# A change to a kernel

A Trainium2 kernel in raw Bass. Each change is traced through the code before it is run; then its result is given, and at the end why.

## The inputs

From the reference program:

~~~python
D_MODEL = 1024
BATCH = 1
SEQ = 256
DEPTH = 1
N_MEM = 256
ATTN_HEADS = 8
ATTN_HEAD_DIM = D_MODEL // 16
DILATED_PATTERNS = ((128, 1), (512, 4), (2048, 16))
RET_HEADS = 4
RET_QK_DIM = D_MODEL // 16
RET_V_DIM = D_MODEL // 8
RET_CHUNK = 128
RET_BASE_EXP = 5
ATTN_WIDTH = ATTN_HEADS * ATTN_HEAD_DIM
RET_QK_WIDTH = RET_HEADS * RET_QK_DIM
RET_V_WIDTH = RET_HEADS * RET_V_DIM
MIX_WIDTH = ATTN_WIDTH + RET_V_WIDTH
IN_PROJ_COLS = 3 * ATTN_WIDTH + 2 * RET_QK_WIDTH + 2 * RET_V_WIDTH
MEM_HEADS = 4
MEM_HEAD_DIM = D_MODEL // MEM_HEADS
N_GROUPS = 4
EXPERTS_PER_GROUP = 8
N_EXPERTS = N_GROUPS * EXPERTS_PER_GROUP
EXPERT_TOP_K = 2
EXPERT_FF = D_MODEL // 2
MOE_BLOCK = 128
NORM_EPS = 1e-6
GN_EPS = 1e-5
NEG_INF = -1e30
DEPTH_2 = 2
HEAD_DIM = 64
BLK = 128
GRID_W = 64
WIN_HEADS = 4
WIN_KV_HEADS = 2
WINDOW = 128
MLA_HEADS = 4
MLA_Q_RANK = 256
MLA_KV_RANK = 128
MLA_NOPE = 64
MLA_ROPE = 32
MLA_V = 64
AX_HEADS = 4
AX_KV_HEADS = 2
DIFF_HEADS = 4
DIFF_QK = 32
def setup_inputs(seed=0):
    out = dict(first_inputs(seed))
    for name, value in second_inputs(seed + 1).items():
        if name != "x":
            out[name + "_2"] = value
    return out
def setup_inputs(seed=0):
    import zlib
    import numpy as np
    out = dict(_drawn_inputs(seed))
    spreads = {}
    factors = {'attn_q_norm_w': 2.729,
     'mem_q_norm_w': 3.449,
     'mem_k_norm_w': 3.367,
     'win_sink_2': 8.0,
     'mla_q_norm_2': 8.0,
     'mla_kv_norm_2': 8.0,
     'ax_q_norm_2': 8.0,
     'ax_k_norm_2': 8.0,
     'diff_subln_2': 8.0}
    for name, (base, spread) in spreads.items():
        noise = np.random.default_rng([zlib.crc32(name.encode()), seed]).standard_normal(out[name].shape)
        drawn = base * np.exp(spread * noise) if base else spread * noise
        out[name] = jnp.asarray(drawn.astype(out[name].dtype))
    for name, factor in factors.items():
        out[name] = (out[name] * factor).astype(out[name].dtype)
    return out
~~~

## The kernel

This version passes the check below. Parts that the changes do not touch are left out, as marked.

~~~python
from contextlib import ExitStack
import numpy as np
import concourse.bass as bass
from concourse import mybir
F32 = mybir.dt.float32
F32R = mybir.dt.float32r
I32 = mybir.dt.int32
ALU = mybir.AluOpType
ACT = mybir.ActivationFunctionType
X = mybir.AxisListType.X
P = 128
S = 256
NT = S // P
D = 1024
KD = D // P
CH = 2048
# ... lines 17 to 23 left out
NE, EG, NG = 32, 8, 4
# ... lines 25 to 30 left out
DFF = 2816
FT = DFF // P
# ... lines 33 to 52 left out
        self.eng, self.sem, self.n, self.base = eng, sem, 0, 0
# ... lines 54 to 65 left out
def build(nc, d_x, d_mem, d_w1, d_we, d_wf, d_w2, d_cT1, d_row1, d_wr, d_cT2, d_row2, d_ln, d_tab, d_bias, d_out):
    ctx = ExitStack()
    with ctx:
        here = [16640]
        def at(name, offset, shape, dt=F32):
            return nc.alloc_sbuf_tensor_at(name, shape, dt, offset=offset)
# ... lines 72 to 83 left out
        before = sb("before", [P, P])
# ... lines 85 to 98 left out
        gcol = sb("gcol", [P, 3 * LAYERS, 2, KD])
        last_turn = sb("last_turn", [P, 1], I32)
        last_pair_at = sb("last_pair_at", [P, 1], I32)
        work = here[0]
        assert work + 59680 + 6144 <= nc.sbuf_usable_end, (work, nc.sbuf_usable_end)
        slot = [ring[:, s * CH:(s + 1) * CH] for s in range(SLOTS)]
        slot += [at(f"more{i}", offset, [P, CH])[:]
                 for i, offset in enumerate((bias_at, bias_at + 4 * CH, work + 32768, work + 32768 + 4 * CH))]
        ring_r = at("ring_r", 16640, [P, SLOTS * CH], F32R)
        slot_r = [ring_r[:, s * CH:(s + 1) * CH] for s in range(SLOTS)]
        xTh = at("xTh", xT_at, [P, KD, S], F32R)
        xTl0 = at("xTl0", work + 45056, [P, KD, S], F32R)
        xTl1 = at("xTl1", work + 24576, [P, KD, S], F32R)
        mTh = at("mTh", 16640 + 10 * 4 * CH, [P, KD, S], F32R)
        mTl = at("mTl", 16640 + 11 * 4 * CH, [P, KD, S], F32R)
        high1 = [slot_r[SLOTS1][:], slot_r[SLOTS1 + 1][:]]
        xTh2 = at("xTh2", work + 36864, [P, KD, S], F32R)
        high2 = [[at("high2_0", xT_at, [P, CH], F32R)[:], at("high2_1", work + 28672, [P, CH], F32R)[:]],
                 [at("high3_0", work + 36864, [P, CH], F32R)[:], at("high3_1", work + 12288, [P, CH], F32R)[:]]]
        proj = at("proj", work, [P, NT, PROJ1])
        xn = at("xn", work, [P, NT, D])
        mq = at("mq", work + 8192, [P, NT, D])
        qkT = at("qkT", work + 24576, [P, 12, S])
        mqT = at("mqT", work + 24576, [P, KD, S])
        mkT = at("mkT", work + 36864, [P, KD, S])
        mkv = at("mkv", work + 45056, [P, MH, NT, MD])
        cat = at("cat", work + 53248, [P, NT, D])
        memt = at("memt", work + 53248, [P, NT, D])
        squared = at("squared", work + 4096, [P, D])
        keys_squared = at("keys_squared", work + 16384, [P, MH, NT, MD])
        tmp = at("tmp", work + 61440, [P, D])
        dec = xT[:, 0:4, :].rearrange("p (b t) s -> p b t s", b=2)
        pT_at = xT[:, 4:8, :].rearrange("p (b t) s -> p b t s", b=2)
        xg = at("xg", work + 8192, [P, KD, P])
        yg = at("yg", work + 12288, [P, D])
        oh = at("oh", work + 16384, [P, NT, TEAM, CAP])
        ohg = at("ohg", work + 17408, [P, NT, TEAM, CAP])
        sT = at("sT", work + 18432, [P, S])
        hmid = at("hmid", work + 19456, [P, 2, P])
        hact = at("hact", work + 20480, [P, 2, P])
        hTe = at("hTe", work + 21504, [P, 2, P])
        route = at("route", work + 22528, [P, 5, NT, NE])
        chosen = at("chosen", work + 24576, [P, NT, NE])[:]
        gates = at("gates", work + 24832, [P, NT, NE])[:]
        ranks = at("ranks", work + 25088, [P, NT, NE])[:]
        whu = [at("whu0", work, [P, CH], F32R), at("whu1", work + 28672, [P, CH], F32R)]
        whd = [at("whd0", work + 8192, [P, D], F32R), at("whd1", work + 36864, [P, D], F32R)]
        wlu = [at("wlu0", work + 53248, [P, CH], F32R), at("wlu1", work + 45056, [P, CH], F32R)]
# ... lines 147 to 152 stand in the diff
        sg = at("sg", bias_at + 4096, [P, 2, S])
        hf = at("hf", bias_at + 6144, [P, 2, S])
        ln = at("ln", bias_at + 8192, [P, 2, D])
        proj2 = at("proj2", work, [P, NT, PROJ2])
        qkT2 = at("qkT2", work + 17664, [P, 18, S])
        cT = at("cT", work + 36096, [P, 3, S])
        qm = at("qm", work + 39168, [P, NT, BH, BQ])
        km = at("km", work + 42240, [P, NT, BH, BQ])
        vm = at("vm", work + 45312, [P, NT, BH, 64])
        cat2 = at("cat2", work + 47360, [P, NT, D])
        lg2 = at("lg2", work + 55552, [P, 2, NT, S + 1])
        tmp2 = at("tmp2", work + 59680, [P, 1536])
        lg1 = at("lg1", work + 61440, [P, 2, NT, S])
        bank = [ctx.enter_context(nc.psum_tensor(f"bank{i}", [P, 512], F32)) for i in range(8)]
        def sem(name):
            return ctx.enter_context(nc.semaphore(name))
        first_in = sem("first_in")
        consts_in = sem("consts_in")
        x_in = [sem(f"x_in{i}") for i in range(NT)]
        mem_in = sem("mem_in")
        xb_ok = sem("xb_ok")
        xa_ok = sem("xa_ok")
        mu_ok = sem("mu_ok")
        ksq = sem("ksq")
        ks_ok = sem("ks_ok")
        mq_bk = sem("mq_bk")
        bias_in = sem("bias_in")
        ln_in = sem("ln_in")
        row_in = sem("row_in")
        d_land = [sem(f"d_land{i}") for i in range(SLOTS)]
        e_land = [sem(f"e_land{i}") for i in range(ESLOTS)]
        dh_ok = sem("dh_ok")
        dlv_ok = sem("dlv_ok")
        dlp_ok = sem("dlp_ok")
        th_ok = sem("th_ok")
        f_land = [sem(f"f_land{i}") for i in range(2)]
        out_done = sem("out_done")
        d_used = sem("d_used")
        e_used = sem("e_used")
        dve_step = sem("dve_step")
        act_step = sem("act_step")
        sumsq = sem("sumsq")
        var_ok = sem("var_ok")
        pow_ok = sem("pow_ok")
        pool_step = sem("pool_step")
        xn_ok = sem("xn_ok")
        t_src = sem("t_src")
        t_ps = sem("t_ps")
        t_out = sem("t_out")
        den_a = sem("den_a")
        den_v = sem("den_v")
        sc_ps = sem("sc_ps")
        lg_ok = sem("lg_ok")
        ex_ok = sem("ex_ok")
        pt_ps = sem("pt_ps")
        pt_ok = sem("pt_ok")
        pv_ps = sem("pv_ps")
        o_ok = sem("o_ok")
        rs_ps = sem("rs_ps")
        rd_in = sem("rd_in")
        rd_ok = sem("rd_ok")
        rp_ok = sem("rp_ok")
        rv_ps = sem("rv_ps")
        ro_ok = sem("ro_ok")
        lgam = sem("lgam")
        gate_ok = sem("gate_ok")
        r_ps = sem("r_ps")
        r_ok = sem("r_ok")
        r_ex = sem("r_ex")
        n_ok = sem("n_ok")
        m_oh = sem("m_oh")
        m_ga = sem("m_ga")
        m_xg = sem("m_xg")
        m_st = sem("m_st")
        m_sT = sem("m_sT")
        m_sg = sem("m_sg")
        m_h = sem("m_h")
        m_hp = sem("m_hp")
        m_hT = sem("m_hT")
        m_yA = sem("m_yA")
        m_yV = sem("m_yV")
        m_sc = sem("m_sc")
        x_ok = sem("x_ok")
        x0_ok = sem("x0_ok")
        half_ok = sem("half_ok")
        sq_a = sem("sq_a")
        xh_ok = sem("xh_ok")
        wh_ok = sem("wh_ok")
# ... lines 241 to 246 stand in the diff
        ta_out = sem("ta_out")
        mla_ps = sem("mla_ps")
        hi_go = sem("hi_go")
        lam_in = sem("lam_in")
        lam_ex = sem("lam_ex")
        block = ctx.enter_context(nc.Block())
        dve_loop = sem("dve_loop")
        rope_ok = sem("rope_ok")
        ax_ok = sem("ax_ok")
        kv_ok = sem("kv_ok")
        f_hv = sem("f_hv")
        rows_in = sem("rows_in")
        gcol_ps = sem("gcol_ps")
        gcol_ok = sem("gcol_ok")
        f_bk = sem("f_bk")
        w_bk = sem("w_bk")
        m_bk = sem("m_bk")
        xc_ok = sem("xc_ok")
        xf_ok = sem("xf_ok")
        xp_ok = sem("xp_ok")
        pre_ok = sem("pre_ok")
        z_ok = sem("z_ok")
        ss, rs = small[:, 0:2], small[:, 4:6]
        rs_sq, rsm = small[:, 2:4], small[:, 6:8]
        ssk = small[:, 236:244].rearrange("p (h t) -> p h t", t=NT)
        rsk = small[:, 244:252].rearrange("p (h t) -> p h t", t=NT)
        ssq = small[:, 8:40].rearrange("p (t h) -> p t h", t=NT)
        rsq = small[:, 40:72].rearrange("p (t h) -> p t h", t=NT)
        nmax = small[:, 72:76].rearrange("p (b t) -> p b t", b=2)
        den = small[:, 76:80].rearrange("p (b t) -> p b t", b=2)
        rden = small[:, 80:84].rearrange("p (b t) -> p b t", b=2)
        lgm = small[:, 84:92]
        lt = small[:, 92:132].rearrange("p (a h) -> p a h", h=8)
        bn = small[:, 132:156].rearrange("p (t c k) -> p t c k", t=NT, c=2)
        mean = small[:, 156:160].rearrange("p (t k) -> p t k", t=NT)
        lam2 = small[:, 160:162]
        nlam = small[:, 162:164]
        nrd = small[:, 164:168].rearrange("p (b t) -> p b t", b=2)
        gs = small[:, 168:232]
        nmean, nmr = small[:, 232:233], small[:, 233:234]
        def tok(i):
            return slice(i * P, (i + 1) * P)
        class Unit:
            def __init__(self, q, k, v, scale, out, bias=None, sink=None, half=None):
                self.q, self.k, self.v, self.scale, self.out = q, k, v, scale, out
                self.bias, self.sink, self.half = bias, sink, half
# ... lines 293 to 345 left out
        last_tile = {(v + RING0) % FSLOTS: v for v in range(FT)}
# ... lines 347 to 349 left out
        last_dense = {s: c for c, s in enumerate(dense_slot)}
# ... lines 351 to 411 left out
        def act_high_T(act, run, weights=None):
            for j in range(4):
                act.wait_ge(t_ps, run.t + (j + 1))
                if weights is None:
# ... lines 416 to 422 left out
        def dve_low_T(dve, run, dst, weights=None):
            for j in range(4):
                dve.wait_ge(th_ok, run.th + (j + 1))
                if weights is None:
# ... lines 427 to 433 left out
                ins.then_inc(t_out, 1)
# ... lines 435 to 447 left out
        for n_c, (e, c) in enumerate(TEAM_CHUNKS):
# ... lines 449 to 456 left out
        def pe_moe(pe, tokens):
            pe.wait_ge(t_out, 38)
# ... lines 459 to 476 left out
            for b in range(4):
                ins = pe.matmul(bank[b][:], zeros[:, 0:P], zeros[:], start=True, stop=False, skip_group_check=True)
            ins.then_inc(m_sc, 1)
            with pe.Fori(0, last_pair + 1) as pair:
                for t in range(2):
# ... lines 482 to 496 left out
                    for e, part in TEAM_ORDER:
                        if part == "u":
                            for c in range(4):
# ... lines 500 to 502 left out
                                for kk in range(2):
                                    k = 2 * c + kk
                                    for q in range(4):
                                        ins = pe.matmul(bank[4 + e % 2][q * CAP:(q + 1) * CAP, 0:2 * P],
                                                        xg[:, k, e * CAP:(e + 1) * CAP], w[:, kk, q],
                                                        start=(k == 0), stop=(k == KD - 1), skip_group_check=True)
# ... lines 509 to 519 left out
                        for c in range(2):
# ... lines 521 to 523 left out
                            for kk in range(2):
                                k = 2 * c + kk
                                for q in range(4):
                                    ins = pe.matmul(bank[6][q * CAP:(q + 1) * CAP, 0:2 * P],
                                                    hTe[:, e % 2, k * CAP:(k + 1) * CAP], w[:, kk, q],
                                                    start=(k == 0), stop=(k == 3), skip_group_check=True)
# ... lines 530 to 533 left out
                    for i in range(NT):
                        for c in range(2):
                            ins = pe.matmul(bank[2 * i + c][:], sT[:, tok(i)], yg[:, c * 512:(c + 1) * 512],
                                            start=False, stop=False, skip_group_check=True)
# ... lines 538 to 543 left out
        def act_moe(act, st):
# ... lines 545 to 565 left out
            def silu(it, e):
                act.wait_ge(e_used, it * 24 + LAST[e, "u"])
                act.activation(hact[:, e % 2], bank[4 + e % 2][:, 0:P], ACT.Silu).then_inc(m_sg, 1)
# ... lines 569 to 590 left out
        def dve_moe(dve, st):
            for j in (1, 3):
                dve.wait_ge(t_ps, 34 + j + 1)
                dve.tensor_tensor(xT[:, 2 * j:2 * j + 2, :], bank[T_MO[j]][:].rearrange("p (b s) -> p b s", b=2),
                                  bc(colw[:, 8, 2 * j:2 * j + 2], S), ALU.mult).then_inc(t_out, 2)
# ... lines 596 to 609 left out
            def first_max(top, key_, vals, order, n, onehot):
                st.link(dve.tensor_reduce(top, vals, X, ALU.max))
                st.link(dve.tensor_tensor(key_, vals, bc(top, n), ALU.is_equal))
                st.link(dve.tensor_tensor(key_, key_, order, ALU.mult))
                st.link(dve.tensor_reduce(top_k, key_, X, ALU.max))
# ... lines 615 to 617 left out
            st.link(dve.tensor_scalar(gkey, gkey, -1.0, -NEG, ALU.add, ALU.mult))
            em4 = em.rearrange("p t (g e) -> p t g e", g=NG)
            st.link(dve.tensor_tensor(em4, el.rearrange("p t (g e) -> p t g e", g=NG), bc(gkey, EG), ALU.add))
            first_max(v1, key, em, desc_e, NE, first)
            st.link(dve.scalar_tensor_tensor(em, first, NEG, em, ALU.mult, ALU.add))
            first_max(v2, key, em, desc_e, NE, second)
            dve.tensor_tensor(gs[:, 8:10], v2, v1, ALU.subtract).then_inc(r_ok, 1)
            st.then(dve.tensor_tensor(chosen, first, second, ALU.add))
            st.sync()
            dve.wait_ge(r_ex, 1)
            dve.tensor_reduce(ggate, gd, X, ALU.add).then_inc(r_ok, 1)
            dve.wait_ge(r_ok, 2)
            st.then(dve.tensor_scalar(p1, gs[:, 8:10], 1.0, None, ALU.add))
# ... lines 631 to 636 left out
            st.then(dve.tensor_tensor(gates, gates, key, ALU.add))
            dve.wait_ge(r_ps, 2)
            rank = bank[1][:, 0:2 * NE].rearrange("p (t n) -> p t n", t=NT)
            st.link(dve.scalar_tensor_tensor(ranks, rank, 1.0, chosen, ALU.add, ALU.mult))
            st.link(dve.tensor_scalar(ranks, ranks, -1.0, None, ALU.add))
            st.link(dve.tensor_reduce(gs[:, 46:47], bank[1][:, 2 * NE:3 * NE], X, ALU.max))
            st.link(dve.tensor_scalar(gs[:, 48:56], iota[:, 0:S:CAP], gs[:, 46:47], float(TEAMS), ALU.is_lt, ALU.mult))
            st.link(dve.tensor_reduce(gs[:, 47:48], gs[:, 48:56], X, ALU.add))
            dve.tensor_scalar(last_turn[:], gs[:, 47:48], -1.0, None, ALU.add).then_inc(n_ok, 1)
            dve.tensor_scalar(last_pair_at[:], gs[:, 47:48], 0.5, -1.0, ALU.mult, ALU.add).then_inc(n_ok, 1)
# ... lines 647 to 682 left out
            for i in range(NT):
                for c in range(2):
# ... lines 685 to 688 left out
                    ins = dve.tensor_tensor(x[:, i, c * 512:(c + 1) * 512], bank[2 * i + c][:],
                                            x[:, i, c * 512:(c + 1) * 512], ALU.add)
# ... lines 691 to 693 left out
        FFN_W = 2 * FT
# ... lines 695 to 702 left out
        def layer_loads(sp, last_pair):
            for p in range(2):
                sp.sem_inc(f_land[p], 16)
            for l in range(LAYERS):
                for f in range(2):
                    g = l * 2 + f
                    def tile(v, p):
                        sp.wait_ge(f_land[p], (g * (FT // 2) + v // 2 + 1) * 16)
                        sp.dma_start(ring[:, ring_tile(v):ring_tile(v) + FTW], d_wf[g * FT + v]).then_inc(f_land[p], 16)
# ... lines 712 to 720 left out
                    with sp.Fori(FSLOTS // 2, FT // 2) as i:
                        for p in range(2):
                            sp.wait_ge(wl_ok, i * 4 + (g * FFN_W + 2 * p + FFN_W + 2 - 2 * FSLOTS))
                            sp.wait_ge(f_land[p], (i + (g * (FT // 2) + 1)) * 16)
                            sp.dma_start(ring[:, bass.ds(ring_tile(i * 2 + p), FTW)],
                                         d_wf[i * 2 + (g * FT + p)]).then_inc(f_land[p], 16)
# ... lines 727 to 734 left out
        def ffn_high(act, g, t, p, down):
            dst, first = (whd[p], 2 * D) if down else (whu[p], 0)
            act.activation(dst[:], ring[:, bass.ds(ring_tile(t) + first, D if down else 2 * D)], ACT.Copy).then_inc(wh_ok, 1)
        def ffn_low(eng, t, p, down, done):
            src, dst, first = (whd[p], wld[p], 2 * D) if down else (whu[p], wlu[p], 0)
            eng.tensor_tensor(dst[:], ring[:, bass.ds(ring_tile(t) + first, D if down else 2 * D)], src[:].bitcast(F32),
                              ALU.subtract).then_inc(done, 1)
        def ffn_low_pieces(eng, t, p, done):
            for c0 in range(0, 2 * D, 512):
                ins = eng.tensor_tensor(wlu[p][:, c0:c0 + 512], ring[:, ring_tile(t) + c0:ring_tile(t) + c0 + 512],
                                        whu[p][:, c0:c0 + 512].bitcast(F32), ALU.subtract)
            ins.then_inc(done, 1)
        def tile_landed(act, g, half, p):
            act.wait_ge(f_land[p], (half + (g * (FT // 2) + 2)) * 16)
# ... lines 749 to 754 left out
        def act_high_down(act, g):
            if g >= 1:
                act.wait_ge(f_dn, g * (FT + 1))
# ... lines 758 to 765 left out
        def pool_affine(pool, st, j, after):
# ... lines 767 to 769 left out
            for i in range(NT):
                for c in range(2):
                    cols = slice(c * 512, (c + 1) * 512)
                    st.then(pool.tensor_tensor(x[:, i, cols], x[:, i, cols], ln[:, 0, cols], ALU.mult))
            st.sync()
            for i in range(NT):
                for c in range(2):
                    cols = slice(c * 512, (c + 1) * 512)
                    ins = pool.tensor_tensor(x[:, i, cols], x[:, i, cols], ln[:, 1, cols], ALU.add)
                    if i + c < 2:
                        st.then(ins)
            st.sync()
            ins.then_inc(xp_ok, 1)
        NORM_T = [l * T2 + T1 + t for l in range(LAYERS) for t in (4, T2 - 4, T2)]
        def clear_sums(pe):
            for b in range(4):
                ins = pe.matmul(bank[b][:], zeros[:, 0:P], zeros[:], start=True, stop=False, skip_group_check=True)
            ins.then_inc(f_dn, 1)
        def pe_norm_T(pe, j, tb, clear=False):
            pe_keep(pe, 7, 12)
            for i in range(NT):
                for b in range(KD):
                    if i == 0 and b == 0:
                        pe.wait_ge(x0_ok, 4 + j)
                    if i == 1 and b == 0:
                        pe.wait_ge(pow_ok, POW1 + j // 3 * POW2 + (2, 6, 8)[j % 3])
                        if clear:
                            clear_sums(pe)
                        else:
                            pe_keep(pe, 0, 4)
                        pe.wait_ge(xc_ok, j + 1)
                    if i == 1 and b == KD // 2:
                        pe.wait_ge(x_ok, 4 + j)
                    ins = pe.transpose(bank[4 + b // 2][:, (b % 2) * S + i * P:(b % 2) * S + (i + 1) * P],
                                       x[:, i, b * P:(b + 1) * P], ident[:])
                    if i == NT - 1 and b % 2 == 1:
                        ins.then_inc(t_ps, 1)
        def pe_ffn(pe, l, f):
            g = l * 2 + f
            tb = l * T2 + (T1 + (0 if f == 0 else T2 - 4))
            if g == 0:
                pe_tiles_T(pe, x, tb, (x0_ok, 3), (x_ok, 3), keep=4)
                clear_sums(pe)
            else:
                pe_norm_T(pe, l * 3 + (f - 1 if f == 0 else 1), tb, clear=True)
            xb = 4 * (g + (g + 1) // 2)
            def up(t, p):
                pe.wait_ge(wl_ok, t * 2 + (g * FFN_W + FFN_W + 1))
# ... lines 818 to 826 stand in the diff
                if g == 0:
                    pe.wait_ge(t_out, tb + 1)
                for low_x in (False, True):
                    for m in range(2):
                        for k in range(KD):
                            if m == 0 and k % 2 == 0:
                                if low_x:
                                    pe.wait_ge(t_out, tb + (k // 2 + 1))
                                else:
# ... lines 836 to 843 stand in the diff
                for v, w in ((hh, whd), (hl, whd), (hh, wld)):
                    ins = pe.matmul(bank[b][:], v[p][:, tok(b // 2)], w[p][:, b % 2 * 512:(b % 2 + 1) * 512],
                                    start=False, stop=False, skip_group_check=True)
                if done is not None:
                    ins.then_inc(done, 1)
                return ins
            def down_ready(t):
                pe.wait_ge(f_h, t + (g * FT + 1))
                pe.wait_ge(wl_ok, t * 2 + (g * FFN_W + FFN_W + 2))
            def down(t, p):
                down_ready(t)
                for i in range(NT):
                    for v, w in ((hh, whd), (hl, whd), (hh, wld)):
                        for c in range(2):
                            ins = pe.matmul(bank[2 * i + c][:], v[p][:, tok(i)], w[p][:, c * 512:(c + 1) * 512],
                                            start=False, stop=False, skip_group_check=True)
                ins.then_inc(f_dn, 1)
            up_first()
            with pe.Fori(0, FT // 2 - 1) as i:
                for p in range(2):
                    up(i * 2 + (p + 1), 1 - p)
                    down(i * 2 + p, p)
            up(FT - 1, 1)
            down_ready(FT - 2)
            for b in range(3):
                down_into(FT - 2, 0, b)
            down_ready(FT - 1)
            for b in range(3):
                down_into(FT - 1, 1, b, f_bk)
            down_into(FT - 2, 0, 3, f_dn)
            down_into(FT - 1, 1, 3, f_dn)
        def act_ffn(act, st, l, f):
            g = l * 2 + f
            tb = l * T2 + (T1 + (0 if f == 0 else T2 - 4))
            if g == 0:
                act_second(act, 0)
                for j in range(4):
                    act.wait_ge(t_ps, tb + (j + 1))
                    act.activation(xh[:, 2 * j:2 * j + 2].rearrange("p k s -> p (k s)"), bank[4 + j][:], ACT.Copy)\
                       .then_inc(xh_ok, 1)
                act_high_down(act, 0)
# ... lines 885 to 892 stand in the diff
                for p in range(2):
                    silu(i * 2 + p, p)
                    down_free(i * 2 + p)
                    ffn_high(act, g, i * 2 + (p + 1), 1 - p, True)
                    tile_landed(act, g, i + 1, p)
                    ffn_high(act, g, i * 2 + (p + 2), p, False)
            j = l * 3 + 2 * f
            if j > 0:
                act.wait_ge(xp_ok, j)
            load_ln(act, j)
            if f == 0:
                act_high(act, run2(l, 0), 0)
            silu(FT - 2, 0)
            down_free(FT - 2)
            ffn_high(act, g, FT - 1, 1, True)
            if f == 1 and l < LAYERS - 1:
                act_first(act, g + 1)
            silu(FT - 1, 1)
            if f == 1 and l < LAYERS - 1:
                act_second(act, g + 1)
                act_high_down(act, g + 1)
                act_norm(act, st, l * 3 + 2)
        def dve_ffn(dve, st, l, f):
            g = l * 2 + f
            tb = l * T2 + (T1 + (0 if f == 0 else T2 - 4))
            if g == 0:
                for j in range(4):
                    dve.wait_ge(t_ps, tb + (j + 1))
                    dve.wait_ge(xh_ok, j + 1)
                    dve.tensor_tensor(xl[:, 2 * j:2 * j + 2].rearrange("p k s -> p (k s)"), bank[4 + j][:],
                                      xh[:, 2 * j:2 * j + 2].rearrange("p k s -> p (k s)").bitcast(F32),
                                      ALU.subtract).then_inc(t_out, 1)
            else:
                dve_norm_T(dve, l * 3 + (f - 1 if f == 0 else 1), xh)
            dve.wait_ge(wh_ok, g * FFN_W + 3)
            ffn_low(dve, 0, 0, True, wl_ok)
            dve.wait_ge(pre_ok, g + 1)
            dve.memset(small[:, 234:235], 0.0).then_inc(wl_ok, 1)
            def low(t, p, down):
# ... lines 932 to 942 stand in the diff
                    hidden(i * 2 + p, p)
                    low(i * 2 + (p + 1), 1 - p, True)
                    low(i * 2 + (p + 2), p, False)
            hidden(FT - 2, 0)
            low(FT - 1, 1, True)
            if f == 1 and l < LAYERS - 1:
                dve_first(dve, g + 1)
            hidden(FT - 1, 1)
        def load_ln(act, j):
            act.dma_start(ln[:].rearrange("p a d -> p (a d)"), d_ln[j]).then_inc(ln_in, 16)
        def norm_sums(dve, st, j, scale, waits, between=None):
            st.sync()
            if j > 0:
                dve.wait_ge(xp_ok, j)
            for b in range(4):
                i, c = b // 2, b % 2
                part = x[:, i, c * 512:(c + 1) * 512]
                dve.wait_ge(*waits[b])
                st.link(dve.scalar_tensor_tensor(part, part, ALPHA / scale, bank[b][:], ALU.mult, ALU.add))
                st.then(dve.bn_stats(bn[:, i, c], part))
                if c == 1:
                    st.sync()
                    st.link(dve.bn_aggr(mean[:, i], bn[:, i].rearrange("p c k -> p (c k)")))
                    if i == 0:
                        st.then(dve.tensor_scalar(nmean, mean[:, 0, 0:1], -1.0, None, ALU.mult))
                        st.sync()
                    dve.tensor_scalar(rs[:, i:i + 1], mean[:, i, 1:2], 1.0, EPS2 / scale ** 2, ALU.mult, ALU.add)\
                       .then_inc(var_ok, 1)
        def norm_pow(j):
            return POW1 + j // 3 * POW2 + (1, 5, 7)[j % 3]
        def layer_norm(dve, st, j, scale, waits):
            norm_sums(dve, st, j, scale, waits)
            dve.wait_ge(pow_ok, norm_pow(j) + 1)
            for c in range(2):
                part = x[:, 1, c * 512:(c + 1) * 512]
                dve.tensor_scalar(part, part, mean[:, 1, 0:1], rs[:, 1:2], ALU.subtract, ALU.mult)\
                   .then_inc((xc_ok, x_ok)[c], 1)
        def act_norm(act, st, j):
            act.wait_ge(pow_ok, norm_pow(j))
            st.link(act.activation(nmr, nmean, ACT.Copy, scale=rs[:, 0:1]))
            act.activation(x[:, 0], x[:, 0], ACT.Identity, bias=nmr, scale=rs[:, 0:1]).then_inc(x0_ok, 1)
        def act_norm_T(act, j, tb):
            act.wait_ge(gcol_ok, 1)
            for k in range(KD):
                if k % 2 == 0:
                    act.wait_ge(t_ps, tb + (k // 2 + 1))
# ... lines 989 to 992 left out
        def dve_norm_T(dve, j, high, paired=False):
# ... lines 994 to 998 left out
            def rest(q):
                dve.wait_ge(xh_ok, j * 4 + 4 + q + 1)
                dve.tensor_tensor(pair(xl, q), pair(xf, q), pair(high, q).bitcast(F32), ALU.subtract).then_inc(t_out, 1)
# ... lines 1002 to 1010 left out
        def last_norm(dve, st, j, scale, waits):
# ... lines 1012 to 1016 left out
            for i in range(NT):
                dve.wait_ge(pow_ok, norm_pow(j) + i)
                dve.scalar_tensor_tensor(x[:, i], x[:, i], rs[:, i:i + 1], ln[:, 1], ALU.mult, ALU.add)\
# ... lines 1020 to 1024 left out
        def pe_layers(pe, tokens):
            for l in range(LAYERS):
# ... lines 1027 to 1029 left out
                for n in range(3):
# ... lines 1031 to 1033 left out
                    pe_part(pe, run2(l, 0), n, xTh2, xl, n, *((tb, None, l * 12 + 5) if n == 0 else ()))
                pe.wait_ge(den_a, l * 3 + (DENA1 + 2))
                pe.wait_ge(den_v, l * 3 + (DENV1 + 2))
                def group(n, b):
                    for h, c in enumerate(QK_COLS[2 * n:2 * n + 2]):
# ... lines 1039 to 1041 left out
                def latents(blocks, b):
                    for h, c in enumerate(blocks):
# ... lines 1044 to 1060 left out
                def between(u):
# ... lines 1062 to 1065 left out
                    if u == 1:
                        pe.wait_ge(t_out, tb + 7)
                        latents((2,), 6)
                    if u == 2:
                        pe.wait_ge(d_land[s], landed)
                        pe.wait_ge(t_out, tb + 9)
# ... lines 1072 to 1089 left out
                    if 9 <= u < 13:
                        j = u - 9
                        pe.wait_ge(t_out, tb + 10 + j)
# ... lines 1093 to 1097 left out
                def before_scores(u):
                    if u in QK_READY:
                        pe.wait_ge(t_out, tb + QK_READY[u])
                pe.wait_ge(ta_out, l + 1)
                pe.wait_ge(t_out, tb + 6)
# ... lines 1103 to 1110 left out
                pe_part(pe, run2(l, 1), 0, xTh, xl, 0, tb + 15, w_bk)
                pe_ffn(pe, l, 1)
        def act_layers(act, st):
            for l in range(LAYERS):
# ... lines 1115 to 1125 left out
                evac_a = [lambda n=n, width=width: evac_act(act, n, l * 4 + (HALF1 + n + 1), proj2[:, 0, n * D:n * D + width], width)
                          for n, width in enumerate((D, D, W3))]
# ... lines 1128 to 1160 left out
        def dve_layers(dve, st):
            for l in range(LAYERS):
# ... lines 1163 to 1166 left out
                layer_norm(dve, st, l * 3, 0.5, [(f_bk, l * 6 + b + 1) for b in range(3)] + [(f_dn, (l * 2 + 1) * (FT + 1))])
# ... lines 1168 to 1172 left out
                dve.tensor_reduce(lam2, prod, X, ALU.add).then_inc(lam_in, 1)
                def squares():
                    dve.wait_ge(den_a, l * 3 + (DENA1 + 1))
                    dve.wait_ge(den_v, l * 3 + (DENV1 + 1))
                    for i in range(NT):
# ... lines 1178 to 1180 left out
                        st.then(dve.tensor_reduce(ssq[:, i, 0:1], lat[:, 0:QW], X, ALU.add))
                        st.then(dve.tensor_reduce(ssq[:, i, 1:2], lat[:, QW:384], X, ALU.add))
                        st.link(dve.tensor_reduce(ssq[:, i, 2:8], ax.rearrange("p (h d) -> p h d", h=6), X, ALU.add))
                    for a, b, width in ((0, 1, QW), (1, 2, KVW), (2, 8, 64)):
                        ins = dve.tensor_scalar(rsq[:, :, a:b], ssq[:, :, a:b], 1.0 / width, EPS2, ALU.mult, ALU.add)
# ... lines 1186 to 1213 left out
                stream(project, run, 2,
                       [lambda n=n, width=width: evac_dve(dve, n, used + PART2[n + 1],
                                                          proj2[:, 1, n * D:n * D + width], width)
                        for n, width in enumerate((D, D, W3))])
                def group(n, b, inc=1, scale=1.0):
                    dve.wait_ge(t_ps, tb + (n + 5 if n < 3 else n + 7))
                    dve.tensor_scalar(qkT2[:, 2 * n:2 * n + 2].rearrange("p k s -> p (k s)"), bank[b][:], scale, None,
                                      ALU.mult).then_inc(t_out, inc)
                def latents(first, n, b, at_t):
                    dve.wait_ge(t_ps, at_t)
                    dve.tensor_tensor(cT[:, first:first + n], bank[b][:, 0:n * S].rearrange("p (b s) -> p b s", b=n),
                                      bc(colw2[:, KD + first:KD + first + n], S), ALU.mult).then_inc(t_out, 1)
# ... lines 1226 to 1232 left out
                def between(u):
# ... lines 1234 to 1249 left out
                    if 9 <= u < 13:
# ... lines 1251 to 1253 left out
                        dve.tensor_scalar(qkT2[0:BQ, at_b:at_b + 2, :],
                                          bank[7 - j % 2][0:BQ].rearrange("p (b s) -> p b s", b=2),
                                          (BQ ** -0.5, 1.0)[j % 2], None, ALU.mult).then_inc(t_out, 1)
                    if u == DIFF_DONE + 1:
# ... lines 1258 to 1260 left out
                        st.link(dve.tensor_reduce(ssq[:, :, 0:4], sq.rearrange("p t (h d) -> p t h d", h=4), X, ALU.add))
                        dve.tensor_scalar(rsq[:, :, 0:4], ssq[:, :, 0:4], 1.0 / 64, EPS2, ALU.mult, ALU.add).then_inc(var_ok, 1)
# ... lines 1263 to 1273 left out
                dve_low_T(dve, run, xl, colw2[:, 0:KD])
# ... lines 1275 to 1280 left out
                waits = [(f_bk, l * 6 + 3 + b + 1) for b in range(3)] + [(f_dn, (l * 2 + 2) * (FT + 1))]
                (layer_norm if l < LAYERS - 1 else last_norm)(dve, st, l * 3 + 2, 0.5, waits)
        def pool_layers(pool, st):
            def rotate(x1, x2, cos, sin, y1, y2, t):
# ... lines 1285 to 1289 left out
                return pool.tensor_tensor(y2, t[2], t[3], ALU.add)
# ... lines 1291 to 1296 left out
            for l in range(LAYERS):
# ... lines 1298 to 1308 left out
                pool_affine(pool, st, l * 3, (t_out, tb + 4))
# ... lines 1310 to 1434 left out
        def pe_T(pe, srcs, base, rows=P):
            for j in range(0, len(srcs), 2):
                n = j // 2
                if n >= 4:
                    pe.wait_ge(t_out, base + (n - 3))
                for b, src in enumerate(srcs[j:j + 2]):
# ... lines 1441 to 1443 left out
        def pe_tiles_T(pe, src, base, wait0, wait1, keep=16):
            pe_keep(pe, 7, keep)
            for i, (ready, value) in enumerate((wait0, wait1)):
# ... lines 1447 to 1452 left out
        def pe_part(pe, run, part, xh, xl, n, tb=None, banks=None, tops=None):
# ... lines 1454 to 1457 left out
            for c in range(first, end):
                split = tops is not None and c == first
                if split:
                    pe.wait_ge(xh_ok, tops)
                elif tb is not None:
                    pe.wait_ge(t_out, tb + (c - first + 1))
# ... lines 1464 to 1470 left out
                def products(kk, i, columns, passes=range(3)):
                    k = (c - first) * per + kk
                    for m in passes:
                        v, w = ((xh, wh), (xh, wl), (xl, wh))[m]
# ... lines 1475 to 1480 left out
                if split:
                    for passes in ((0, 1), (2,)):
                        if passes == (2,):
                            pe.wait_ge(t_out, tb + 1)
# ... lines 1485 to 1491 left out
                else:
                    for i in range(NT):
                        for c0 in halves:
                            for kk in range(per):
                                ins = products(kk, i, [c0])
                            if c0 < halves[-1]:
                                if banks is not None:
# ... lines 1499 to 1508 left out
        def pe_dense1(pe, n0, banks, xl, chunks=range(4), tb=None, staggered=True):
            for c in chunks:
                n = n0 + c
                if tb is not None:
                    pe.wait_ge(t_out, tb + c + 1)
                pe.wait_ge(*low_at(n))
                wh, wl = (w.rearrange("p (k n) -> p k n", k=2) for w in (high1[n % 2], slot_r[n % SLOTS1]))
                def products(kk, i, columns):
                    k = 2 * c + kk
                    for m, (v, w) in enumerate(((xTh, wh), (xTh, wl), (xl, wh))):
# ... lines 1519 to 1536 left out
        def pe_mem(pe, n, b, halves=range(NT)):
            pe.wait_ge(*low_at(n))
            wh, wl = (w.rearrange("p (k n) -> p k n", k=KD) for w in (high1[n % 2], slot_r[n % SLOTS1]))
            for i in halves:
                for k in range(KD):
                    for m, (v, w) in enumerate(((mTh, wh), (mTh, wl), (mTl, wh))):
# ... lines 1543 to 1555 left out
        def pe_pair_T(pe, srcs, b):
            for h, src in enumerate(srcs):
# ... lines 1558 to 1560 left out
        def act_high_pair(act, t, b, dst, j, weights):
            act.wait_ge(t_ps, t)
            for h in range(2):
                k = 2 * j + h
                ins = act.activation(dst[:, k], bank[b][:, h * S:(h + 1) * S], ACT.Copy,
                                     scale=1.0 if weights is None else weights[:, k:k + 1])
            ins.then_inc(th_ok, 1)
        def dve_low_pair(dve, th, b, high, dst, j, weights):
            dve.wait_ge(th_ok, th)
            for h in range(2):
                k = 2 * j + h
                ins = dve.scalar_tensor_tensor(dst[:, k], bank[b][:, h * S:(h + 1) * S],
                                               1.0 if weights is None else weights[:, k:k + 1],
                                               high[:, k].bitcast(F32), ALU.mult, ALU.subtract)
            ins.then_inc(t_out, 1)
# ... lines 1576 to 1594 left out
        def dve_key_T(dve, h):
            dve.wait_ge(t_ps, 27 + h)
            dve.tensor_tensor(mkT[:, 2 * h:2 * h + 2, :], bank[KEY_T[h]][:].rearrange("p (b s) -> p b s", b=2),
                              bc(colw[:, 2, 2 * h:2 * h + 2], S), ALU.mult).then_inc(t_out, 1)
# ... lines 1599 to 1615 left out
        def dve_T(dve, dst, nblocks, base, weights=None, rows=P):
            for j in range(0, nblocks, 2):
# ... lines 1618 to 1620 left out
                if weights is None:
# ... lines 1622 to 1624 left out
                ins.then_inc(t_out, 1)
        def pe_keep(pe, b, n):
            for _ in range(n):
                pe.matmul(bank[b][:], zeros[:, 0:P], zeros[:], start=True, stop=True, skip_group_check=True)
# ... lines 1629 to 1678 left out
        def act_units(act, units, lg, n0, old=0, between=None):
            for u, unit in enumerate(units):
# ... lines 1681 to 1686 left out
                for i in range(NT):
                    if unit.bias is None:
                        src, dst, scale = bank[b][:, i * S:(i + 1) * S], lg[:, b, i, 0:S], unit.scale
                    else:
                        w = S + (unit.sink is not None)
# ... lines 1692 to 1702 left out
        def dve_logits(dve, st, u, n, unit, lg, old):
# ... lines 1704 to 1709 left out
            if unit.bias is None:
                dve.tensor_reduce(nmax[:, b], src, X, ALU.max, negate=True).then_inc(lg_ok, 1)
                return
            w = S + (unit.sink is not None)
            st.then(dve.scalar_tensor_tensor(lg[:, b, :, 0:S], src, unit.scale, unit.bias, ALU.mult, ALU.add))
            if unit.sink is not None:
                st.then(dve.tensor_copy(lg[:, b, :, S:w], unit.sink.unsqueeze(1).to_broadcast([P, NT, 1])))
            st.sync()
            dve.tensor_reduce(nmax[:, b], lg[:, b, :, 0:w], X, ALU.max, negate=True).then_inc(lg_ok, 1)
        def dve_output(dve, st, u, n, unit):
# ... lines 1720 to 1723 left out
            if unit.half == 1:
                st.link(dve.tensor_scalar(nrd[:, b], rden[:, b], nlam[:, 0:1], None, ALU.mult))
                for i in range(NT):
                    ins = dve.scalar_tensor_tensor(unit.out[:, i], src[:, i], nrd[:, b, i:i + 1], unit.out[:, i],
                                                   ALU.mult, ALU.add)
# ... lines 1729 to 1766 left out
        def power(pool, st, dst, src, scale, eps):
            st.link(pool.tensor_scalar(dst, src, scale, eps, ALU.mult, ALU.add))
# ... lines 1769 to 1806 left out
        def _(pe):
# ... lines 1808 to 1814 left out
            pe.wait_ge(t_out, 4)
            pe_rows_T(pe, memt, T_IN, [(mem_in, 16)] * 4)
            pe_dense1(pe, IN1, BANKS_IN[0], xTl0, range(2, 4), staggered=False)
            pe.wait_ge(t_out, 8)
# ... lines 1819 to 1829 left out
            for j in range(4, 6):
                pe.wait_ge(t_out, 8 + j - 3)
# ... lines 1832 to 1835 left out
            pe.wait_ge(t_out, 14)
# ... lines 1837 to 1872 left out
            def scores(u):
                pe.wait_ge(ex_ok, AH + u - 1)
                pe.wait_ge(t_out, (27, 28, 29, 30)[u])
# ... lines 1876 to 1878 left out
            def probs_T(u):
                pe.wait_ge(pt_ok, AH + u - 1)
                if u == 0:
                    pe.wait_ge(t_out, 29)
                pe_probs_T(pe, u, AH + u, lg1, 0)
            def values(u):
                pe.wait_ge(o_ok, AH + u - 1)
                pe.wait_ge(mu_ok, MH + u + 1)
                if u == 1:
                    pe.wait_ge(t_out, 30)
                pe_values(pe, u, AH + u, units1[AH + u], 0)
            def memory_values(h):
                if h < 2:
                    pe.wait_ge(t_out, 28)
# ... lines 1893 to 1933 left out
        def _(act):
# ... lines 1935 to 1978 left out
            act.activation(proj[:, :, 2560:3072], proj[:, :, 2560:3072], ACT.Silu).then_inc(gate_ok, 1)
# ... lines 1980 to 2048 left out
        def _(dve):
            st = Steps(dve, dve_step)
            dve.sem_inc(wl_ok, 2 * FT)
# ... lines 2052 to 2060 left out
            def qk_squares(i):
                t = tmp[:].rearrange("p (h w) -> p h w", h=2 * AH)
                st.link(dve.tensor_tensor(t, qk_heads[i], qk_heads[i], ALU.mult))
                return dve.tensor_reduce(ssq[:, i, 0:2 * AH], t, X, ALU.add)
            def qk_T(j):
                dve.wait_ge(t_ps, 9 + j)
                dve.tensor_tensor(qkT[:, 2 * j:2 * j + 2, :], bank[T_IN[j % 4]][:].rearrange("p (b s) -> p b s", b=2),
                                  bc(colw[:, 3:5].rearrange("p a b -> p (a b)")[:, 2 * j:2 * j + 2], S), ALU.mult).then_inc(t_out, 1)
# ... lines 2069 to 2108 left out
            dve.tensor_scalar(lt[:, 2], lt[:, 1], 1.0, None, ALU.add).then_inc(lgam, 1)
            dve.wait_ge(lgam, 4)
            st.link(dve.tensor_scalar(lt[:, 4], lt[:, 4], 0.0, None, ALU.max))
            st.link(dve.tensor_tensor(lgm, lt[:, 3], lt[:, 4], ALU.add))
            st.link(dve.tensor_scalar(lgm, lgm, -1.0, None, ALU.mult))
            def exponents(h):
# ... lines 2115 to 2117 left out
                dve.scalar_tensor_tensor(dec[:, h % 2], rel[:, 1], lgm[:, RH + h:RH + h + 1], dec[:, h % 2],
                                         ALU.mult, ALU.add).then_inc(rd_in, 1)
# ... lines 2120 to 2155 left out
            def residual(k, n, banks, at_bk):
                for i in range(NT):
                    for h in range(2):
# ... lines 2159 to 2164 left out
                        dve.tensor_tensor(part, bank[banks[2 * i + h]][:], part, ALU.add)\
# ... lines 2166 to 2184 left out
            def mq_T(j):
                dve.wait_ge(t_ps, 23 + j)
                dve.tensor_tensor(mqT[:, 2 * j:2 * j + 2, :], bank[T_MQ[j]][:].rearrange("p (b s) -> p b s", b=2),
                                  bc(colw[:, 7, 2 * j:2 * j + 2], S), ALU.mult).then_inc(t_out, 1)
# ... lines 2189 to 2192 left out
            st.then(dve.tensor_reduce(ssq[:, 1, 0:MH], squares, X, ALU.add))
# ... lines 2194 to 2209 left out
            def maxima(u):
# ... lines 2211 to 2214 left out
                st.link(dve.tensor_reduce(nmax[:, b], src, X, ALU.max, negate=True))
# ... lines 2216 to 2241 left out
def lay_out(a):
# ... lines 2243 to 2256 left out
    gate = a["w_exp_gate"][0].reshape(NE, 4, 2, P, 4, P)
    up = a["w_exp_up"][0].reshape(NE, 4, 2, P, 4, P)
    gu = np.stack([gate, up], 5).transpose(0, 1, 3, 2, 4, 5, 6).reshape(NE, 4, P, CH)
    down = a["w_exp_down"][0].reshape(NE, 2, 2, P, D).transpose(0, 1, 3, 2, 4).reshape(NE, 2, P, CH)
    we = np.concatenate([gu, down], 1).reshape(NE * 6, P, CH)
    g = a["ffn_w_gu_2"].reshape(LAYERS, 2, KD, P, 2, FT, P).transpose(0, 1, 5, 3, 2, 4, 6).reshape(LAYERS * 2, FT, P, 2 * D)
    dn = a["ffn_w_down_2"].reshape(LAYERS * 2, FT, P, D)
    wf = np.concatenate([g, dn], 3).reshape(LAYERS * 2 * FT, P, FTW)
# ... lines 2265 to 2267 left out
    cols = np.concatenate([ob + np.arange(416), oc + q64, oc + np.arange(256, 512),
                           oa + q64, oa + np.arange(256, 512), od + np.arange(768)])
    w2 = []
    for l in range(LAYERS):
        dense = chunks(a["w_in_2"][l][:, cols], [D, D, W3])
# ... lines 2273 to 2320 left out
    b2 = np.stack([tiled(-s * dist + (window if i < 4 else 0.0)) for i, s in enumerate(slopes)], 1)
# ... lines 2322 to 2336 left out
~~~

## The check

Each version is built for the chip and then run in the instruction-level simulator with its race detector on. The run must end, and the outputs must be finite and agree with the reference within bounds. A version can fail by a data race, a semaphore race, a deadlock, NaN or inf, wrong values, a read of memory that it has not written, or a refusal by the build. The simulator fills memory that was never written with NaN and refuses most reads of bytes that still belong to an earlier tile.

## Change 1, to the kernel above

~~~diff
--- before.py
+++ after.py
@@ -147,6 +147,7 @@
         wld = [at("wld0", work + 61440, [P, D], F32R), at("wld1", work + 40960, [P, D], F32R)]
         xh = at("xh", work + 12288, [P, KD, S], F32R)
         xl = at("xl", work + 20480, [P, KD, S], F32R)
+        xhl = at("xhl", work + 12288, [P, 2, KD, S], F32R)
         xf = at("xf", work + 20480, [P, KD, S])
         hh = [at(f"hh{i}", bias_at + i * 1024, [P, S], F32R) for i in range(2)]
         hl = [at(f"hl{i}", bias_at + 2048 + i * 1024, [P, S], F32R) for i in range(2)]
@@ -241,6 +242,7 @@
         wl_ok = sem("wl_ok")
         f_gu = sem("f_gu")
         f_sg = sem("f_sg")
+        f_ga = sem("f_ga")
         f_h = sem("f_h")
         f_dn = sem("f_dn")
         c_a = sem("c_a")
@@ -818,9 +820,11 @@
                 for m in range(2):
                     for k in range(KD):
                         cols = slice(k * 2 * P + m * P, k * 2 * P + (m + 1) * P)
-                        for n, (w, v) in enumerate(((whu, xh), (whu, xl), (wlu, xh))):
-                            ins = pe.matmul(bank[4 + p][:, m * S:(m + 1) * S], w[p][:, cols], v[:, k],
-                                            start=(k == 0 and n == 0), stop=(k == KD - 1 and n == 2))
+                        into = bank[4 + 2 * p + m]
+                        pe.matmul(into[:].rearrange("p (a s) -> p a s", a=2), whu[p][:, cols], xhl[:, :, k],
+                                  start=(k == 0), stop=False, skip_group_check=True)
+                        ins = pe.matmul(into[:, 0:S], wlu[p][:, cols], xh[:, k],
+                                        start=False, stop=(k == KD - 1), skip_group_check=True)
                 ins.then_inc(f_gu, 1)
             def up_first():
                 pe.wait_ge(wl_ok, g * FFN_W + FFN_W + 1)
@@ -836,8 +840,8 @@
                                     pe.wait_ge(xh_ok, xb + (k // 2 + 1))
                             cols = slice(k * 2 * P + m * P, k * 2 * P + (m + 1) * P)
                             for w, v in (((whu, xl),) if low_x else ((whu, xh), (wlu, xh))):
-                                ins = pe.matmul(bank[4][:, m * S:(m + 1) * S], w[0][:, cols], v[:, k],
-                                                start=(not low_x and m == 0 and k == 0 and w is whu), stop=False,
+                                ins = pe.matmul(bank[4 + m][:, S if low_x else 0:2 * S if low_x else S], w[0][:, cols],
+                                                v[:, k], start=(not low_x and k == 0 and w is whu), stop=False,
                                                 skip_group_check=True)
                 ins.then_inc(f_gu, 1)
             def down_into(t, p, b, done=None):
@@ -885,8 +889,8 @@
             else:
                 act_norm_T(act, l * 3 + (f - 1 if f == 0 else 1), tb)
             def silu(t, p):
-                act.wait_ge(f_gu, t + (g * FT + 1))
-                act.activation(sg[:, p], bank[4 + p][:, 0:S], ACT.Silu).then_inc(f_sg, 1)
+                act.wait_ge(f_ga, t + (g * FT + 1))
+                act.activation(sg[:, p], sg[:, p], ACT.Silu).then_inc(f_sg, 1)
             def down_free(t):
                 act.wait_ge(f_dn, t + (g * (FT + 1) + 1))
             with act.Fori(0, FT // 2 - 1) as i:
@@ -932,11 +936,16 @@
                 dve.wait_ge(wh_ok, t * 2 + (g * FFN_W + (2 if down else 1)))
                 ffn_low(dve, t, p, down, wl_ok)
             def hidden(t, p):
+                gate, upper = bank[4 + 2 * p], bank[5 + 2 * p]
+                dve.wait_ge(f_gu, t + (g * FT + 1))
+                dve.tensor_reduce(sg[:, p], gate[:].rearrange("p (a s) -> p s a", a=2), X, ALU.add).then_inc(f_ga, 1)
+                dve.tensor_reduce(hf[:, p], upper[:].rearrange("p (a s) -> p s a", a=2), X, ALU.add).then_inc(f_hv, 1)
                 dve.wait_ge(f_sg, t + (g * FT + 1))
-                dve.tensor_tensor(hf[:, p], sg[:, p], bank[4 + p][:, S:2 * S], ALU.mult).then_inc(f_hv, 1)
-                dve.wait_ge(f_hv, t * 2 + (g * FT * 2 + 1))
+                dve.wait_ge(f_hv, t * 3 + (g * FT * 3 + 1))
+                dve.tensor_tensor(hf[:, p], sg[:, p], hf[:, p], ALU.mult).then_inc(f_hv, 1)
+                dve.wait_ge(f_hv, t * 3 + (g * FT * 3 + 2))
                 dve.tensor_copy(hh[p][:], hf[:, p]).then_inc(f_hv, 1)
-                dve.wait_ge(f_hv, t * 2 + (g * FT * 2 + 2))
+                dve.wait_ge(f_hv, t * 3 + (g * FT * 3 + 3))
                 dve.tensor_tensor(hl[p][:], hf[:, p], hh[p][:].bitcast(F32), ALU.subtract).then_inc(f_h, 1)
             with dve.Fori(0, FT // 2 - 1) as i:
                 for p in range(2):
~~~

### Trace

1. The diff, hunk by hunk.
 - Layout: `xhl` at work+12288, [P, 2, KD, S] F32R, over `xh` and `xl`.
 - Semaphores: new `f_ga`.
 - `up`: the target moves from `bank[4 + p]` to `bank[4 + 2*p + m]`. One 512-column product with `xhl[:, :, k]`, then `wlu` times `xh` into columns 0:S.
 - `up_first`: the target becomes `bank[4 + m]`, high products in 0:S and low ones in S:2S, with `start` at k=0 for each m.
 - `silu`: waits `f_ga` and works in place on `sg[:, p]`.
 - `hidden`: two DVE reductions of PSUM into `sg` and `hf`, and `f_hv` rises three per tile instead of two.

2. Does `xhl` cover the right bytes? `xh` takes KD*S*4 = 8*256*4 = 8192 bytes per partition from work+12288, ending at work+20480, where `xl` begins. Index 0 of the pair is `xh` and index 1 is `xl`. `xhl[:, :, k]` is [P, 2, 256], 512 fp32 columns, and the output is one whole 2 KiB bank. This fits the Trainium skill's PSUM page: one matmul output within one bank. The writers are the existing ones under `xh` and `xl`, awaited through `xh_ok` and `t_out` in `up_first` before any `up`. No size fault here.

3. Accumulation bits. In `up`, k=0 has `start=True` over all 512 columns, and later products add. In `up_first`, m=0, k=0 starts on bank 4 columns 0:256; the flag clears the bank's bits. The low pass then writes 256:512 with no start, so k=0 overwrites and k=1..7 add. Bank 5 receives its own start at m=1, k=0. The reduction over `a` sums high and low halves. The arithmetic is the old three-product sum.

4. Counts in `hidden`. For g=0, t=0: the gate reduction gives `f_ga`=1, and `silu(0)` waits 1. The upper reduction gives `f_hv`=1, and DVE waits 0*3+1 before the product. The product gives 2, awaited by the copy; the copy gives 3, awaited by the low part. At t=10 the waits are 31, 32, 33, and at t=21 they are 64, 65, 66. For g=1 the base is 66. All agree with three increments per tile of 22 tiles. ACT no longer waits `f_gu`, but `f_ga` follows DVE's own `f_gu` wait, so ACT's overwriting of `whu` for t+2 is still behind PE's tile t.

5. In-place `sg`: DVE writes it, ACT reads and writes it after `f_ga`, and DVE reads it after `f_sg`. The next DVE write to the same half is tile t+2, whose `f_gu` follows PE's `down(t)`, which waited `f_h` for tile t. The last read of `hf` by the low subtraction is also behind that `f_h`. Both reductions have fp32 output and a single PSUM input, and DVE can read PSUM. Closed.

6. Reuse of banks in the loop. t=0 uses banks 4, 5; t=1 uses 6, 7; t=2 again 4, 5. `up(2, 0)` is issued after `down(0, 0)`, whose `down_ready(0)` waits `f_h` ≥ 1, after both reductions of tile 0. At the end, tile 21 in banks 6, 7 is read before `f_h` = 22, which `down_ready(21)` awaits. Down sums stay in banks 0 to 3. Closed.

7. Who still holds banks 5, 6 and 7 when FFN g=0 begins? The transposes put x in banks 4 to 7. ACT copies `bank[4 + j][:]` to `xh`, incrementing `xh_ok`. DVE then reads the same bank again: `dve.tensor_tensor(xl[...], bank[4 + j][:], xh..., ALU.subtract).then_inc(t_out, 1)`. Thus bank 5 is free only at `t_out` ≥ tb+2.

8. PE in `up_first`, g=0: `wl_ok` ≥ 45, then `pe.wait_ge(t_out, tb + 1)`, which frees bank 4 only. In the high pass, m=0, k=0,2,4,6 wait `xh_ok` ≥ 1,2,3,4. These are ACT increments; they show ACT's read of bank 5 done and say nothing of DVE. Then m=1, k=0 has no wait, and now writes `bank[5][:, 0:256]` with `start=True`. The waits for `t_out` tb+2 to tb+4 come only in the low pass, after all 16 (m, k) steps of the high pass.

9. Could `wl_ok` ≥ 45 close it? DVE seeds 2*FT = 44. Printed DVE increments per g are: 1 (down 0), 1 (memset), 40 in the loop of ten trips, and 1 for the last down, totalling 43. FFN_W is 44, so one more increment per g lies in lines left out; `dve_first(dve, g + 1)`, called before the next FFN's norm, fits it. Then 45 is the up tile 0 part, 46 down 0 and 47 the memset, which match `up(1)` waiting 47 and `down_ready(0)` waiting 46. On this reading 45 arrives before the `xl` loop. The explicit `t_out` tb+1 wait after it fits too: it would be redundant if 45 came after that loop.

10. Does ACT carry the order? ACT's `xh` copies for j=2 and j=3 wait only `t_ps`, so `xh_ok`=4 can hold while DVE is still at j=0 or j=1. PE's `t_out` tb+1 shows j=0 finished. The DVE read of bank 5 and the PE write of bank 5 therefore have no edge. Both touch columns 0:256 on all partitions. The old code kept tile 0 in bank 4 and touched bank 5 only in `up(1)`, after the low pass had waited tb+4. The PSUM page calls such a pair of engines on one bank a collision, even for different columns.

11. Banks 6 and 7 are first written in `up(1, 1)`, after `t_out` ≥ tb+4, so they are safe. For g ≥ 1 the printed `rest(q)` subtracts from `xf` in SBUF, so bank 5 there appears to be read by ACT alone, covered by `xh_ok`; part of those helpers is left out.

12. Weighing: shapes, sums and counters hold. The fault is the missing order between DVE's second `xl` subtraction on bank 5 and PE's m=1 start in `up_first` at g=0. Even if DVE usually finishes in time, nothing enforces it, so a race detector should report it first. The remaining doubt is the left-out increment of `wl_ok`. The forecast is a data race on PSUM bank 5.

Verdict before the run: it fails with a data race (chance of passing: 12 in 100).

### Result

The version read memory that it had not written, or went out of bounds.

~~~text
RuntimeError: Attempt to read data for sbuf tensor xhl_121 (id: 78) accessed memory that's potentially conflicting with
  - xh_119 (line 71, 
~~~

## Trying a fix

The message refuses a read through `xhl_121` because its bytes potentially conflict with `xh_119`; line 71 is the `return` of `at`, and the text is cut there. ACT and DVE write work+12288 to work+28672 through the tensors `xh` and `xl`. `up` is the first to read them through a third tensor, `xhl[:, :, k]`, added by the layout line. Equal addresses do not pass ownership. A repair must let writers and readers share one tensor; views of `xhl` do so without copies, also for the other printed uses of `xl`. A separate slip is that of step 10: the m=1 start in `up_first` writes bank 5 with only `t_out` tb+1 awaited. It needs tb+2 before that product.

~~~diff
--- before.py
+++ after.py
@@ -146,7 +146,6 @@
         wlu = [at("wlu0", work + 53248, [P, CH], F32R), at("wlu1", work + 45056, [P, CH], F32R)]
         wld = [at("wld0", work + 61440, [P, D], F32R), at("wld1", work + 40960, [P, D], F32R)]
-        xh = at("xh", work + 12288, [P, KD, S], F32R)
-        xl = at("xl", work + 20480, [P, KD, S], F32R)
         xhl = at("xhl", work + 12288, [P, 2, KD, S], F32R)
+        xh, xl = xhl[:, 0], xhl[:, 1]
         xf = at("xf", work + 20480, [P, KD, S])
         hh = [at(f"hh{i}", bias_at + i * 1024, [P, S], F32R) for i in range(2)]
@@ -834,4 +833,6 @@
                     for m in range(2):
                         for k in range(KD):
+                            if not low_x and m == 1 and k == 0:
+                                pe.wait_ge(t_out, tb + 2)
                             if m == 0 and k % 2 == 0:
                                 if low_x:
~~~

Views keep every address and shape, and the pair is now written and read through one tensor. The new wait orders DVE's subtraction from bank 5 before PE's first write there; DVE's increments need nothing from `up_first`, so it should not deadlock. Counts and space stay unchanged. The risks are left-out uses of `xh` or `xl` that need a tensor rather than a view, an ownership test coarser than bytes, and a later fault that the refusal hid. Chance of passing: 77 in 100.

The patched version passed the check.

The run confirms that both hunks together pass the check; no run tested the bank 5 wait alone, and the patched version was not run on a chip. The views only quiet the check, since addresses and data stay the same, and they keep the wide product; the wait is a separate repair of the missing order on bank 5. The wait lacks `g == 0`, so it likely adds unneeded order at g ≥ 1; the helpers that would settle this are partly left out. "With only `t_out` tb+1 awaited" holds at g = 0, where `xh_ok` and `wl_ok` are awaited too.

## Why change 1 failed

The stated check decides the case: it refuses most reads of bytes that still belong to an earlier tensor through another one laid over them, and this matmul's read of `xhl` is one. Before the change, the printed FFN products read these bytes as `xh` and `xl`, the names under which they were written. The views leave addresses and data as they were, so a chip reads the same bytes under either naming.

On a chip. Only the checker objects to this; by the code and the pages no harm to the result on a chip follows (not run).

The trace in hindsight. Step 2 went wrong. It noted that "The writers are the existing ones under `xh` and `xl`" and closed with "No size fault here", taking equal addresses and completed writes as enough for a read under a third allocation. It had the fact that the stated check turns on and did not apply it.

Steps 7 to 10 found that the printed lines give no order on bank 5 at g = 0, with the doubt about the left-out `wl_ok` increment stated. The patched version orders it with the added wait. Step 12 ranked this race first; whether the detector would have reported it is not shown, since the refused read stopped the run and both hunks were then applied together. The refused read does not depend on timing. The counts of steps 4 and 9, 31 to 33, 64 to 66 and 43 printed `wl_ok` increments, stand.

To carry over. When a change adds a second fixed-address allocation over live buffers, check that the bytes are written under that same allocation before it is read; matching offsets and waits do not satisfy this checker. Rank such a refusal, which every schedule reaches, above a race whose missing order rests partly on lines left out.
